# A change to a kernel

A Trainium2 kernel in Tile. Each change is traced through the code before it is run; then its result is given, and at the end why.

## The inputs

From the reference program:

~~~python
D_MODEL = 1024
BATCH = 1
SEQ = 1024
DEPTH = 1
SB_HEADS = 8
SB_HEAD_DIM = 64
SB_WIDTH = SB_HEADS * SB_HEAD_DIM
Q_BLOCK = 128
HG_HEADS = 4
HG_KEY_DIM = 128
HG_VAL_DIM = 128
HG_KEY_WIDTH = HG_HEADS * HG_KEY_DIM
HG_WIDTH = HG_HEADS * HG_VAL_DIM
HG_CHUNK = 64
MIX_WIDTH = SB_WIDTH + HG_WIDTH
FFN_HIDDEN = -(-8 * D_MODEL // (3 * 256)) * 256
IN_SIZES = (SB_WIDTH, SB_WIDTH, SB_WIDTH, HG_KEY_WIDTH, HG_KEY_WIDTH,
            HG_WIDTH, HG_WIDTH, D_MODEL, D_MODEL)
IN_WIDTH = sum(IN_SIZES)
EPS = 1e-6
kernel_name = "stickbreaking_hgrn2_gated_hybrid_block"
_drawn_inputs = setup_inputs
def setup_inputs(seed: int = 0) -> dict:
    key = jax.random.key(seed)
    ks = jax.random.split(key, 13)
    n = jax.random.normal
    f32 = jnp.float32
    return {
        "x": n(ks[0], (BATCH, SEQ, D_MODEL), f32),
        "norm1_g": 1.0 + 0.02 * n(ks[1], (DEPTH, D_MODEL), f32),
        "w_in": n(ks[2], (DEPTH, D_MODEL, IN_WIDTH), f32) * D_MODEL ** -0.5,
        "q_norm_g": 1.0 + 0.02 * n(ks[3], (DEPTH, SB_HEAD_DIM), f32),
        "k_norm_g": 1.0 + 0.02 * n(ks[4], (DEPTH, SB_HEAD_DIM), f32),
        "lb_table": 0.5 * n(ks[5], (DEPTH + 1, HG_KEY_WIDTH), f32),
        "hg_norm_g": 1.0 + 0.02 * n(ks[6], (DEPTH, HG_VAL_DIM), f32),
        "w_branch": n(ks[7], (DEPTH, MIX_WIDTH, D_MODEL), f32) * SB_WIDTH ** -0.5,
        "w_out": n(ks[8], (DEPTH, D_MODEL, D_MODEL), f32) * D_MODEL ** -0.5,
        "norm2_g": 1.0 + 0.02 * n(ks[9], (DEPTH, D_MODEL), f32),
        "w_ffn_gate": n(ks[10], (DEPTH, D_MODEL, FFN_HIDDEN), f32) * D_MODEL ** -0.5,
        "w_ffn_up": n(ks[11], (DEPTH, D_MODEL, FFN_HIDDEN), f32) * D_MODEL ** -0.5,
        "w_ffn_down": n(ks[12], (DEPTH, FFN_HIDDEN, D_MODEL), f32) * FFN_HIDDEN ** -0.5,
    }
def setup_inputs(seed=0):
    import zlib
    import numpy as np
    out = dict(_drawn_inputs(seed))
    spreads = {}
    factors = {'norm1_g': 3.997,
     'q_norm_g': 23.23,
     'k_norm_g': 32.13,
     'lb_table': 2.899,
     'hg_norm_g': 8.0,
     'norm2_g': 12.999}
    for name, (base, spread) in spreads.items():
        noise = np.random.default_rng([zlib.crc32(name.encode()), seed]).standard_normal(out[name].shape)
        drawn = base * np.exp(spread * noise) if base else spread * noise
        out[name] = __import__('jax').numpy.asarray(drawn.astype(out[name].dtype))
    for name, factor in factors.items():
        out[name] = (out[name] * factor).astype(out[name].dtype)
    return out
~~~

## The kernel

This version passes the check below. Parts that the changes do not touch are left out, as marked.

~~~python
from contextlib import ExitStack
import concourse.bass as bass
import concourse.tile as tile
from concourse import mybir
from concourse._compat import with_exitstack
from concourse.masks import make_identity
F32 = mybir.dt.float32
F32R = mybir.dt.float32r
I8 = mybir.dt.int8
U8 = mybir.dt.uint8
AF = mybir.ActivationFunctionType
ALU = mybir.AluOpType
PSUM = bass.MemoryType.PSUM
DRAM = bass.MemoryType.DRAM
P = 128
S = 1024
D = 1024
KT = D // P
HALF = 512
NFT = 22
NP = NFT // 2
EPS = 1e-6
NEG = -float(2.0**100)
LEVELS = [64, 32, 16, 8, 4, 2, 1]
GROUP = 3
ORDER = [1, 6, 2, 5, 7, 4, 3]
NGATE = 10
NT = 9
NA = 8
V_N1, V_N2, V_Q, V_K, V_HG, V_LB = 0, 8, 16, 17, 18, 19
V_W = 27
@with_exitstack
def hybrid_block(ctx: ExitStack, tc, xT, wi, wb, wo, wg, wu, wd, vec, outT):
    nc = tc.nc
    nc.scalar.preload_act_table_set("natural_log_exp_and_others")
    const = ctx.enter_context(tc.tile_pool(name="const", bufs=1))
    wpool = ctx.enter_context(tc.tile_pool(name="wpool", bufs=4))
    psum_st = ExitStack()
    psum = psum_st.enter_context(tc.tile_pool(name="psum", bufs=2, space=PSUM))
    dpool = ctx.enter_context(tc.tile_pool(name="dpool", bufs=1, space=DRAM))
    def bank(tag, bufs):
        return psum.tile([P, 512], F32, tag=tag, bufs=bufs, name=tag)
    def pj():
        return bank("pj", 2)
    def pz():
        return bank("z", 3)
    def pm():
        return bank("ms", 3)
    vt = const.tile([P, V_W], F32, name="vt")
    nc.sync.dma_start(vt, vec)
    def load_w(src, pool=None):
        t = (pool or wpool).tile([P, 1024], F32, tag="w", bufs=2, name="w32")
        nc.sync.dma_start(t, src)
        return t
    def split(src, pool=None, hi_eng="act", tags=("oh", "ol")):
        pool = pool or wpool
        hi = pool.tile([P, 512], F32R, tag=tags[0], name=tags[0])
        lo = pool.tile([P, 512], F32R, tag=tags[1], name=tags[1])
        if hi_eng == "pool":
            nc.gpsimd.tensor_scalar(hi, src, 1.0, 0.0, op0=ALU.mult, op1=ALU.add)
        else:
            nc.scalar.copy(hi, src)
        nc.vector.tensor_tensor(lo, src, hi.bitcast(F32), op=ALU.subtract)
        return hi, lo
    def get_w(src, hi_eng="act"):
        t = load_w(src)
        return [split(t[:, 512 * i:512 * i + 512], hi_eng=hi_eng) for i in range(2)]
    c1 = ExitStack()
    const1 = c1.enter_context(tc.tile_pool(name="const1", bufs=1, side="right"))
    ident = const1.tile([P, P], F32, name="ident")
    make_identity(nc, ident)
    ident_r = const1.tile([P, P], F32R, name="ident_r")
    nc.vector.tensor_copy(ident_r, ident)
    ones_r = const.tile([P, P], F32R, name="ones_r")
    bones_r = const1.tile([P, P], F32R, name="bones_r")
    mask_r = const1.tile([P, P], F32R, name="mask_r")
    eps_t = const.tile([P, 1], F32, name="eps_t")
    one_t = const.tile([P, 1], F32, name="one_t")
    qg = const.tile([P, 1], F32, name="qg")
    lb = const.tile([P, 4], F32, name="lb")
    omlb = const.tile([P, 4], F32, name="omlb")
    nomlb = const.tile([P, 4], F32, name="nomlb")
    lvl_mask = []
    nc.vector.memset(eps_t, EPS)
    nc.vector.memset(one_t, 1.0)
    with tc.tile_pool(name="setup", bufs=1) as sp:
        t = sp.tile([P, P], F32, tag="t", name="t")
        nc.vector.memset(t, 1.0)
        nc.vector.tensor_copy(ones_r, t)
        t2 = sp.tile([P, P], F32, tag="t2", name="t2")
        nc.vector.memset(t2, 0.0)
        nc.vector.memset(t2[0:64, 0:64], 1.0)
        nc.vector.memset(t2[64:128, 64:128], 1.0)
        nc.vector.tensor_copy(bones_r, t2)
        t3 = sp.tile([P, P], F32, tag="t3", name="t3")
        nc.gpsimd.memset(t3, NEG)
        nc.gpsimd.affine_select(
            out=t3, in_=t3, pattern=[[1, P]], compare_op=ALU.is_ge, fill=0.0,
            base=0, channel_multiplier=-1)
        nc.vector.tensor_copy(mask_r, t3)
        for m in LEVELS:
            mk = const1.tile([P, 4, 64 // m, m], I8, name=f"mk{m}")
            nc.gpsimd.memset(mk, 1.0)
            nc.gpsimd.affine_select(
                out=mk, in_=mk, pattern=[[0, 4], [-2 * m, 64 // m], [0, m]],
                compare_op=ALU.is_ge, fill=0.0, base=0, channel_multiplier=1)
            nc.gpsimd.affine_select(
                out=mk, in_=mk, pattern=[[0, 4], [2 * m, 64 // m], [0, m]],
                compare_op=ALU.is_ge, fill=0.0, base=m - 1, channel_multiplier=-1)
# ... lines 110 to 112 left out
        mx = sp.tile([P, 4], F32, tag="mx", name="mx")
        e0 = sp.tile([P, 4], F32, tag="e0", name="e0")
        e1 = sp.tile([P, 4], F32, tag="e1", name="e1")
# ... lines 116 to 125 left out
    def hs(h):
        return slice(h * HALF, (h + 1) * HALF)
    def mm3(out, w, kts, a, h, first=True, last=True):
        n = len(kts)
        for i, (kw, ka) in enumerate(kts):
            hi, lo = w[kw // 4]
            ws = slice(kw % 4 * P, (kw % 4 + 1) * P)
            nc.tensor.matmul(out, hi[:, ws], a[ka][0][:, hs(h)], start=first and i == 0, stop=False)
            nc.tensor.matmul(out, hi[:, ws], a[ka][1][:, hs(h)], start=False, stop=False)
            nc.tensor.matmul(out, lo[:, ws], a[ka][0][:, hs(h)], start=False,
                             stop=last and i == n - 1)
    full = [(k, k) for k in range(KT)]
    def rstd_of(dst, ss, n):
        nc.scalar.activation(dst, ss, AF.Ln, bias=eps_t, scale=1.0 / n)
        nc.scalar.activation(dst, dst, AF.Exp, scale=-0.5)
    def block_norm(src, gcol, dst, tmp):
        for h in range(2):
            ss = pm()
            for k in range(KT):
                sq = tmp.tile([P, HALF], F32, tag="sq", name="sq")
                sh = tmp.tile([P, HALF], F32R, tag="sqh", name="sqh")
                sl = tmp.tile([P, HALF], F32R, tag="sql", name="sql")
                nc.scalar.activation(sq, src[k][:, hs(h)], AF.Square)
                nc.gpsimd.tensor_scalar(sh, sq, 1.0, 0.0, op0=ALU.mult, op1=ALU.add)
                nc.vector.tensor_tensor(sl, sq, sh.bitcast(F32), op=ALU.subtract)
                nc.tensor.matmul(ss, ones_r, sh, start=k == 0, stop=False)
                nc.tensor.matmul(ss, ones_r, sl, start=False, stop=k == KT - 1)
            r = tmp.tile([P, HALF], F32, tag="rs", name="rs")
            rstd_of(r, ss, D)
            for k in range(KT):
                y = tmp.tile([P, HALF], F32, tag="sq", name="y")
                nc.vector.scalar_tensor_tensor(
                    y, src[k][:, hs(h)], vt[:, gcol + k:gcol + k + 1], r,
                    op0=ALU.mult, op1=ALU.mult)
                hi, lo = dst[k]
                nc.scalar.copy(hi[:, hs(h)], y)
                nc.vector.tensor_tensor(lo[:, hs(h)], y, hi[:, hs(h)].bitcast(F32),
                                        op=ALU.subtract)
    def a_set(pool):
        return [(pool.tile([P, S], F32R, name=f"ah{k}"), pool.tile([P, S], F32R, name=f"al{k}"))
                for k in range(KT)]
    o_d = [dpool.tile([P, S], F32, name=f"o_d{i}") for i in range(KT)]
    sig_d = [dpool.tile([P, S], F32, name=f"sig_d{i}") for i in range(2 * KT)]
    act_d = [dpool.tile([P, 4 * HALF], F32, name=f"act_d{i}") for i in range(NP)]
    h_d = [dpool.tile([P, S], F32, name=f"h_d{i}") for i in range(KT)]
    xst = ExitStack()
    xn = a_set(xst.enter_context(tc.tile_pool(name="xnp", bufs=1)))
    with tc.tile_pool(name="prep", bufs=1) as pp, tc.tile_pool(name="prept", bufs=3) as pt:
        x32 = [pp.tile([P, S], F32, name=f"x32_{k}") for k in range(KT)]
        for h in range(2):
            for k in range(KT):
                nc.sync.dma_start(x32[k][:, hs(h)], xT[k][:, hs(h)])
        block_norm(x32, V_N1, xn, pt)
    with ExitStack() as st1:
        stk = st1.enter_context(tc.tile_pool(name="stk", bufs=1))
        att = st1.enter_context(tc.tile_pool(name="att", bufs=3))
        hgp = st1.enter_context(tc.tile_pool(name="hgp", bufs=1))
        def sigmoid_parts(x, tmp, tag):
            a = tmp(tag)
            nc.scalar.activation(a, x, AF.Abs)
            nc.scalar.activation(a, a, AF.Exp, scale=-1.0)
            nc.scalar.activation(a, a, AF.Ln, bias=one_t)
            nc.vector.scalar_tensor_tensor(a, x, 0.0, a, op0=ALU.min, op1=ALU.subtract)
            nc.scalar.activation(a, a, AF.Exp)
            return a
        def proj(col):
            w = get_w(wi[col], "pool")
            for h in range(2):
                ps = pj()
                mm3(ps, w, full, xn, h)
                yield h, ps
        def att_in(j, out):
            nat = {}
            for nm, col, g in (("q", j, qg), ("k", 4 + j, vt[:, V_K:V_K + 1])):
                hi = stk.tile([P, S], F32R, tag="h" + nm, name="nat_hi")
                lo = stk.tile([P, S], F32R, tag="l" + nm, name="nat_lo")
                nat[nm] = (hi, lo)
                for h, ps in proj(col):
                    x = att.tile([P, HALF], F32, tag="aa", bufs=NA, name="qx")
                    nc.scalar.copy(x, ps)
                    sq = att.tile([P, HALF], F32, tag="aa", bufs=NA, name="qsq")
                    nc.scalar.activation(sq, x, AF.Square)
                    sh = att.tile([P, HALF], F32R, tag="th", bufs=2, name="qsh")
                    sl = att.tile([P, HALF], F32R, tag="tl", bufs=2, name="qsl")
                    nc.gpsimd.tensor_scalar(sh, sq, 1.0, 0.0, op0=ALU.mult, op1=ALU.add)
                    nc.vector.tensor_tensor(sl, sq, sh.bitcast(F32), op=ALU.subtract)
                    ss = pm()
                    nc.tensor.matmul(ss, bones_r, sh, start=True, stop=False)
                    nc.tensor.matmul(ss, bones_r, sl, start=False, stop=True)
                    rstd_of(sq, ss, 64)
                    nc.vector.scalar_tensor_tensor(x, x, g, sq, op0=ALU.mult, op1=ALU.mult)
                    nc.scalar.copy(hi[:, hs(h)], x)
                    nc.vector.tensor_tensor(lo[:, hs(h)], x, hi[:, hs(h)].bitcast(F32),
                                            op=ALU.subtract)
                    yield
            vx = stk.tile([P, S], F32, tag="vx", name="vx")
            for h, ps in proj(8 + j):
                nc.scalar.copy(vx[:, hs(h)], ps)
                yield
            out["nat"], out["vx"] = nat, vx
        def att_stack(data):
            nat = data["nat"]
            qs = [stk.tile([P, S], F32R, tag=f"qs{e}", name=f"qs{e}") for e in range(2)]
            ks = [[stk.tile([P, S], F32R, tag=f"ks{e}{i}", name=f"ks{e}{i}")
                   for i in range(2)] for e in range(2)]
            for e in range(2):
                for i in range(2):
                    nc.sync.dma_start(qs[e][64 * i:64 * i + 64].bitcast(F32),
                                      nat["q"][i][64 * e:64 * e + 64].bitcast(F32))
                for i in range(2):
                    for d in range(2):
# ... lines 237 to 239 left out
            vv = stk.tile([P, 8, 4, 64], F32R, tag="vv", name="vv")
# ... lines 241 to 251 left out
        def attention(j, data):
            qs, ks, vv = data["qs"], data["ks"], data["vv"]
            for sb in range(4):
                ot = att.tile([P, 256], F32, tag="ot", bufs=2, name="ot")
                for e in range(2):
                    wt = {}
                    for tb in (2 * sb, 2 * sb + 1):
# ... lines 259 to 261 left out
                        for c0, c1 in spans:
# ... lines 263 to 271 left out
                            a = att.tile([P, 512], F32, tag="aa", bufs=NA, name="aa")[:, :w]
# ... lines 273 to 276 left out
                            c = att.tile([P, 512], F32, tag="aa", bufs=NA, name="cc")[:, :w]
# ... lines 278 to 282 left out
                            y = att.tile([P, 512], F32, tag="ww", bufs=5, name="ww")[:, :w]
# ... lines 284 to 288 left out
                    for p in range(sb + 1):
# ... lines 290 to 299 left out
                        th = att.tile([P, 512], F32R, tag="th", bufs=2, name="th")
                        tl = att.tile([P, 512], F32R, tag="tl", bufs=2, name="tl")
# ... lines 302 to 313 left out
                    tmp = att.tile([P, 256], F32, tag="pvt", bufs=1, name="pvt")
# ... lines 315 to 318 left out
        def tl(tag, shape=(P, HALF), dt=F32, bufs=1):
            if tuple(shape) == (P, HALF) and tag[0] != "x":
                return hgp.tile(list(shape), dt, tag="t", bufs=NT, name=tag)
            return hgp.tile(list(shape), dt, tag=tag, bufs=bufs, name=tag)
        def hg_in(hd, xs, names):
            for nm in names:
                for h, ps in proj({"q": 12, "f": 16, "i": 20, "g": 24}[nm] + hd):
                    x = tl("x" + nm, bufs=2)
                    nc.scalar.copy(x, ps)
                    xs[nm, h] = x
                    yield
        def hgrn(hd, xs):
# ... lines 331 to 333 left out
            for h in range(2):
# ... lines 335 to 439 left out
                yield step
        def gate(i, tmp):
            for h, ps in proj(28 + i):
                x = tmp("xf", bufs=2)
                nc.scalar.copy(x, ps)
                s = sigmoid_parts(x, tmp, "sg")
                nc.sync.dma_start(sig_d[i][:, hs(h)], s)
                yield
        def chain(gens, n):
            for g in gens:
                for _ in g:
                    yield 1.0 / n
        def run(gens):
            prog = [0.0] * len(gens)
            live = set(range(len(gens)))
            while live:
                i = min(live, key=lambda k: prog[k])
                try:
                    prog[i] += next(gens[i])
                except StopIteration:
                    live.discard(i)
        pdat = [dict() for _ in range(4)]
        hdat = [dict() for _ in range(4)]
        run([chain([att_in(0, pdat[0]), hg_in(0, hdat[0], "fqi")], 12)])
        for u in range(4):
            att_stack(pdat[u])
            nxt = [hg_in(u, hdat[u], "g")]
            if u < 3:
                nxt += [att_in(u + 1, pdat[u + 1]), hg_in(u + 1, hdat[u + 1], "fqi")]
                n = 14
            else:
                nxt += [gate(i, tl) for i in range(NGATE)]
                n = 2 + 2 * NGATE
            run([attention(u, pdat[u]), hgrn(u, hdat[u]), chain(nxt, n)])
    c1.close()
    st2 = ExitStack()
    op_ = st2.enter_context(tc.tile_pool(name="opool", bufs=1, side="right", reuse_waits="tile"))
    mt = st2.enter_context(tc.tile_pool(name="mt", bufs=2, side="right", reuse_waits="tile"))
    oo = []
    for k in range(KT):
        t = mt.tile([P, S], F32, tag="ld", bufs=2, name="o32")
        nc.sync.dma_start(t, o_d[k])
        hi = op_.tile([P, S], F32R, name=f"oh{k}")
        lo = op_.tile([P, S], F32R, name=f"ol{k}")
        nc.scalar.copy(hi, t)
        nc.vector.tensor_tensor(lo, t, hi.bitcast(F32), op=ALU.subtract)
        oo.append((hi, lo))
    for i in range(NGATE, 2 * KT):
        for _ in gate(i, lambda t, bufs=2: mt.tile([P, HALF], F32, tag=t, bufs=2, name=t)):
            pass
    xst.close()
    mst = ExitStack()
    mx = a_set(mst.enter_context(tc.tile_pool(name="mxp", bufs=1, reuse_waits="tile")))
    for i in range(KT):
        w = get_w(wb[i])
        s0 = mt.tile([P, S], F32, tag="s0", bufs=1, name="s0")
        s1 = mt.tile([P, S], F32, tag="s1", bufs=1, name="s1")
        nc.sync.dma_start(s0, sig_d[i])
        nc.sync.dma_start(s1, sig_d[KT + i])
        for h in range(2):
            y0, y1 = pj(), pz()
            mm3(y0, w, full[:4], oo, h)
            mm3(y1, w, full[4:], oo, h)
            t0 = mt.tile([P, HALF], F32, tag="t0", name="t0")
            t1 = mt.tile([P, HALF], F32, tag="t1", name="t1")
            nc.vector.tensor_tensor(t0, y0, s0[:, hs(h)], op=ALU.mult)
            nc.vector.tensor_tensor(t1, y1, s1[:, hs(h)], op=ALU.mult)
            nc.vector.tensor_tensor(t0, t0, t1, op=ALU.add)
            nc.scalar.copy(mx[i][0][:, hs(h)], t0)
            nc.vector.tensor_tensor(mx[i][1][:, hs(h)], t0, mx[i][0][:, hs(h)].bitcast(F32),
                                    op=ALU.subtract)
    st2.close()
    fst = ExitStack()
    fpool = fst.enter_context(tc.tile_pool(name="fpool", bufs=1, side="right", reuse_waits="tile"))
    fop = {p: [None] * 4 for p in ORDER}
    rr = [fpool.tile([P, HALF], F32, name=f"rr{h}") for h in range(2)]
    def b_ops(blk, make):
        b11, b12, b21, b22 = blk
        make(1, b11)
        make(2, b21)
        make(3, b22)
        nc.vector.tensor_tensor(b22, b22, b12, op=ALU.subtract)
        make(7, b22)
        nc.vector.tensor_tensor(b12, b12, b11, op=ALU.subtract)
        make(5, b12)
        nc.gpsimd.tensor_tensor(b11, b22, b11, op=ALU.add)
        make(6, b11)
        nc.gpsimd.tensor_tensor(b21, b21, b11, op=ALU.subtract)
        make(4, b21)
    with tc.tile_pool(name="wot", bufs=4, reuse_waits="tile") as ot_:
        ss = [pm(), pm()]
        for i in range(4):
            blk = {}
            for e in range(2):
                k = i + 4 * e
                w = get_w(wo[k])
                for h in range(2):
                    xx = ot_.tile([P, HALF], F32, tag="xx", bufs=3, name="xx")
                    nc.sync.dma_start(xx, xT[k][:, hs(h)])
                    ps = pj()
                    mm3(ps, w, full, mx, h)
                    nc.vector.tensor_tensor(xx, ps, xx, op=ALU.add)
                    nc.sync.dma_start(h_d[k][:, hs(h)], xx)
                    y = ot_.tile([P, HALF], F32, tag="yy", name="yy")
                    nc.gpsimd.tensor_scalar(y, xx, vt[:, V_N2 + k:V_N2 + k + 1], None,
                                            op0=ALU.mult)
                    blk[e, h] = y
                    sq = ot_.tile([P, HALF], F32, tag="xx", bufs=3, name="sq")
                    nc.scalar.activation(sq, xx, AF.Square)
                    sh, sl = split(sq)
                    nc.tensor.matmul(ss[h], ones_r, sh, start=i == 0 and e == 0, stop=False)
                    nc.tensor.matmul(ss[h], ones_r, sl, start=False, stop=i == 3 and e == 1)
            def make(p, src):
                hi = fpool.tile([P, HALF], F32R, name=f"fh{p}_{i}")
                lo = fpool.tile([P, HALF], F32R, name=f"fl{p}_{i}")
                nc.scalar.copy(hi, src)
                nc.vector.tensor_tensor(lo, src, hi.bitcast(F32), op=ALU.subtract)
                fop[p][i] = (hi, lo)
            b_ops((blk[0, 0], blk[0, 1], blk[1, 0], blk[1, 1]), make)
        for h in range(2):
            rstd_of(rr[h], ss[h], D)
    mst.close()
    psum_st.close()
    psum2 = ctx.enter_context(tc.tile_pool(name="psum2", bufs=8, space=PSUM, reuse_waits="tile"))
    def fb():
        return psum2.tile([P, 512], F32, tag="f", name="f")
    def a_ops(pool, a11, a12, a21, a22):
        ops = {1: split(a11, pool)}
        s2 = pool.tile([P, 512], F32, tag="s2", bufs=2, name="s2")
        nc.gpsimd.tensor_tensor(a21, a11, a21, op=ALU.subtract)
        nc.gpsimd.tensor_tensor(s2, a22, a21, op=ALU.subtract)
        ops[6] = split(s2, pool)
        ops[2] = split(a12, pool)
        nc.gpsimd.tensor_tensor(a11, s2, a11, op=ALU.add)
        ops[5] = split(a11, pool)
        ops[7] = split(a21, pool)
        ops[4] = split(a22, pool)
        nc.gpsimd.tensor_tensor(a12, a12, s2, op=ALU.subtract)
        ops[3] = split(a12, pool)
        return ops
    def prod(out, a, bl, start):
        n = len(bl)
        for k in range(n):
            ws = slice(k * P, (k + 1) * P)
            nc.tensor.matmul(out, a[0][:, ws], bl[k][0], start=start and k == 0, stop=False, skip_group_check=True)
            nc.tensor.matmul(out, a[0][:, ws], bl[k][1], start=False, stop=False, skip_group_check=True)
            nc.tensor.matmul(out, a[1][:, ws], bl[k][0], start=False, stop=k == n - 1, skip_group_check=True)
    with ExitStack() as sta:
        wA = sta.enter_context(tc.tile_pool(name="wA", bufs=4, reuse_waits="tile"))
        fa = sta.enter_context(tc.tile_pool(name="fa", bufs=2, reuse_waits="tile"))
        def winograd(pool, src, p, c):
            ta, tb = load_w(src[p], pool), load_w(src[p + NP], pool)
            a = a_ops(pool, ta[:, :512], ta[:, 512:], tb[:, :512], tb[:, 512:])
            x, y, z = fb(), fb(), fb()
            p1 = fa.tile([P, HALF], F32, tag="p1", name="p1")
            prod(x, a[1], fop[1], True)
            nc.scalar.copy(p1, x)
            prod(y, a[6], fop[6], True)
            nc.vector.tensor_tensor(c[:, 1], y, p1, op=ALU.add)
            prod(x, a[2], fop[2], False)
            prod(z, a[5], fop[5], True)
            prod(y, a[7], fop[7], False)
            nc.vector.tensor_tensor(c[:, 3], y, p1, op=ALU.add)
            nc.vector.tensor_tensor(c[:, 3], z, c[:, 3], op=ALU.add)
            prod(y, a[4], fop[4], False)
            nc.vector.tensor_tensor(c[:, 2], y, p1, op=ALU.add)
            prod(z, a[3], fop[3], False)
            nc.vector.tensor_tensor(c[:, 1], z, c[:, 1], op=ALU.add)
            return x
        for p in range(NP):
            g = fa.tile([P, 4, HALF], F32, tag="g", name="g")
            x = winograd(wpool, wg, p, g)
            nc.vector.tensor_tensor(g[:, 0], x, rr[0], op=ALU.mult)
            for b in range(1, 4):
                nc.gpsimd.tensor_tensor(g[:, b], g[:, b], rr[b % 2], op=ALU.mult)
            nc.scalar.activation(g, g, AF.Silu)
            for b in range(4):
                nc.gpsimd.tensor_tensor(g[:, b], g[:, b], rr[b % 2], op=ALU.mult)
            c = fa.tile([P, 4, HALF], F32, tag="c", name="c")
            x = winograd(wA, wu, p, c)
            nc.vector.tensor_tensor(c[:, 0], x, g[:, 0], op=ALU.mult)
            for b in range(1, 4):
                nc.vector.tensor_tensor(c[:, b], c[:, b], g[:, b], op=ALU.mult)
            nc.sync.dma_start(act_d[p], c.rearrange("p b t -> p (b t)"))
    fst.close()
    wB = ctx.enter_context(tc.tile_pool(name="wB", bufs=3 * GROUP, reuse_waits="tile"))
    fB = ctx.enter_context(tc.tile_pool(name="fB", bufs=1, reuse_waits="tile"))
    hb = [fB.tile([P, S], F32, name=f"hb{k}") for k in range(KT)]
    acc1 = [fB.tile([P, HALF], F32, name=f"acc{d}") for d in range(4)]
    for g0 in range(0, NP, GROUP):
        ps_ = list(range(g0, min(g0 + GROUP, NP)))
        A, B = {o: {} for o in ORDER}, {o: {} for o in ORDER}
        raw = {}
        for p in ps_:
            ta = wB.tile([P, 1024], F32, tag="w", bufs=2 * GROUP + 2, name="w32")
            tb = wB.tile([P, 1024], F32, tag="w", bufs=2 * GROUP + 2, name="w32")
            nc.sync.dma_start(ta, wd[p])
            nc.sync.dma_start(tb, wd[p + NP])
            c = fB.tile([P, 4, HALF], F32, tag="c", bufs=GROUP + 1, name="c")
            nc.sync.dma_start(c.rearrange("p b t -> p (b t)"), act_d[p])
            raw[p] = (ta, tb, c)
        if g0 == 0:
            for k in range(KT):
                nc.sync.dma_start(hb[k], h_d[k])
        s2 = {}
        for o in ORDER:
            for p in ps_:
# ... lines 647 to 651 left out
                elif o == 6:
                    s2[p] = wB.tile([P, 512], F32, tag="s2", bufs=GROUP, name="s2")
                    t3 = wB.tile([P, 512], F32, tag="t3", bufs=GROUP, name="t3")
# ... lines 655 to 680 left out
        last = ps_[-1] == NP - 1
        X, Y, Z = {}, {}, {}
        def step(o, bank, start):
            for d in range(4):
                if start:
                    bank[d] = fb()
                for p in ps_:
                    hi, lo = A[o][p]
                    ws = slice(d * P, (d + 1) * P)
                    bh, bl = B[o][p]
                    nc.tensor.matmul(bank[d], hi[:, ws], bh, start=start and p == ps_[0],
                                     stop=False, skip_group_check=True)
                    nc.tensor.matmul(bank[d], hi[:, ws], bl, start=False, stop=False, skip_group_check=True)
                    nc.tensor.matmul(bank[d], lo[:, ws], bh, start=False,
                                     stop=p == ps_[-1], skip_group_check=True)
        def add(dst, src):
            nc.vector.tensor_tensor(dst, src, dst, op=ALU.add)
        step(1, X, True)
        for d in range(4):
            if g0 == 0:
                nc.vector.tensor_copy(acc1[d], X[d])
            else:
                add(acc1[d], X[d])
        if last:
            for d in range(4):
                for k, h in ((d, 1), (d + 4, 0), (d + 4, 1)):
                    nc.gpsimd.tensor_tensor(hb[k][:, hs(h)], hb[k][:, hs(h)], acc1[d], op=ALU.add)
        step(6, Y, True)
        for d in range(4):
            add(hb[d][:, hs(1)], Y[d])
        step(2, X, False)
        for d in range(4):
            add(hb[d][:, hs(0)], X[d])
            if last:
                nc.sync.dma_start(outT[d][:, hs(0)], hb[d][:, hs(0)])
        step(5, Z, True)
        for d in range(4):
            add(hb[d + 4][:, hs(1)], Z[d])
        step(7, Y, False)
        for d in range(4):
            add(hb[d + 4][:, hs(1)], Y[d])
            if last:
                nc.sync.dma_start(outT[d + 4][:, hs(1)], hb[d + 4][:, hs(1)])
        step(4, Y, False)
        for d in range(4):
            add(hb[d + 4][:, hs(0)], Y[d])
            if last:
                nc.sync.dma_start(outT[d + 4][:, hs(0)], hb[d + 4][:, hs(0)])
        step(3, Z, False)
        for d in range(4):
            add(hb[d][:, hs(1)], Z[d])
            if last:
                nc.sync.dma_start(outT[d][:, hs(1)], hb[d][:, hs(1)])
def _layout(inputs):
    import numpy as np
    def tiles(w):
        w = np.asarray(w)[0]
        k, n = w.shape
        return np.ascontiguousarray(
            w.reshape(k // P, P, n // P, P).transpose(2, 1, 0, 3)).reshape(n // P, P, k)
    g = {k: np.asarray(v) for k, v in inputs.items()}
    col = lambda v: np.ascontiguousarray(v.reshape(-1, P).T)
    vec = np.concatenate([
        col(g["norm1_g"][0]), col(g["norm2_g"][0]),
        np.concatenate([g["q_norm_g"][0]] * 2)[:, None],
        np.concatenate([g["k_norm_g"][0]] * 2)[:, None],
        g["hg_norm_g"][0][:, None], col(g["lb_table"][0]), col(g["lb_table"][1])], axis=1)
    return {
        "xT": np.ascontiguousarray(g["x"][0].T).reshape(KT, P, S),
        "wi": tiles(g["w_in"]), "wb": tiles(g["w_branch"]), "wo": tiles(g["w_out"]),
        "wg": tiles(g["w_ffn_gate"]), "wu": tiles(g["w_ffn_up"]),
        "wd": np.ascontiguousarray(g["w_ffn_down"][0]).reshape(NFT, P, D),
        "vec": np.ascontiguousarray(vec),
    }
def build(arrays):
    import concourse.bacc as bacc
    nc = bacc.Bacc("TRN2", target_bir_lowering=False, num_devices=1,
                   dynamic_dma_scratch_size=1024)
    args = [nc.dram_tensor(k, v.shape, F32, kind="ExternalInput").ap() for k, v in arrays.items()]
    args.append(nc.dram_tensor("outT", (KT, P, S), F32, kind="ExternalOutput").ap())
    with tile.TileContext(nc) as tc:
        hybrid_block(tc, *args)
    return nc
def kernel(**inputs):
    import numpy as np
    from concourse.bass_utils import run_bass_kernel_spmd
    arrays = _layout(inputs)
    nc = build(arrays)
    r = run_bass_kernel_spmd(nc, [arrays], core_ids=[0])
    out = np.asarray(r.results[0]["outT"]).reshape(D, S)
    return np.ascontiguousarray(out.T).reshape(1, S, D)
~~~

## The check

Each version is built for the chip and then run in the instruction-level simulator with its race detector on. The run must end, and the outputs must be finite and agree with the reference within bounds. A version can fail by a data race, a semaphore race, a deadlock, NaN or inf, wrong values, a read of memory that it has not written, or a refusal by the build. The simulator fills memory that was never written with NaN and refuses most reads of bytes that still belong to an earlier tile. Tile gives a tile its slot at its first write; tiles of one tag take their slots in the order in which the code first writes them, while other ready work may be reordered; a deadlock over slots is found when the kernel is built. The race detector takes semaphore waits and drains, with what follows from them, as order. Queue order serves between TensorE's matmuls and transposes, except in the row-tile case below; on another engine it does not order a compute instruction's write after an earlier compute instruction's read, whatever the distance. It also counts as data races, when nothing orders them, two engines on one PSUM bank and 32-partition quadrant, reads included; two matmuls from different row tiles of one tiling mode into one bank and quadrant; and two Pool instructions in which different Q7 cores both read or both write the same 16 partitions, the cores being counted from each operand's start partition. A wait on an engine's compute instruction covers its earlier compute instructions. Most reads of SBUF or PSUM bytes last written under another tensor's name are refused, padding included.

## Change 1, to the kernel above

~~~diff
--- before.py
+++ after.py
@@ -68,7 +68,6 @@
     c1 = ExitStack()
     const1 = c1.enter_context(tc.tile_pool(name="const1", bufs=1, side="right"))
     ident = const1.tile([P, P], F32, name="ident")
-    make_identity(nc, ident)
     ident_r = const1.tile([P, P], F32R, name="ident_r")
     nc.vector.tensor_copy(ident_r, ident)
     ones_r = const.tile([P, P], F32R, name="ones_r")
@@ -83,16 +82,15 @@
     lvl_mask = []
     nc.vector.memset(eps_t, EPS)
     nc.vector.memset(one_t, 1.0)
-    with tc.tile_pool(name="setup", bufs=1) as sp:
-        t = sp.tile([P, P], F32, tag="t", name="t")
-        nc.vector.memset(t, 1.0)
-        nc.vector.tensor_copy(ones_r, t)
+    def setup(sp):
+        make_identity(nc, ident)
+        nc.vector.tensor_copy(ident_r, ident)
         t2 = sp.tile([P, P], F32, tag="t2", name="t2")
         nc.vector.memset(t2, 0.0)
         nc.vector.memset(t2[0:64, 0:64], 1.0)
         nc.vector.memset(t2[64:128, 64:128], 1.0)
         nc.vector.tensor_copy(bones_r, t2)
-        t3 = sp.tile([P, P], F32, tag="t3", name="t3")
+        t3 = sp.tile([P, P], F32, tag="t2", name="t3")
         nc.gpsimd.memset(t3, NEG)
         nc.gpsimd.affine_select(
             out=t3, in_=t3, pattern=[[1, P]], compare_op=ALU.is_ge, fill=0.0,
@@ -138,29 +136,6 @@
     def rstd_of(dst, ss, n):
         nc.scalar.activation(dst, ss, AF.Ln, bias=eps_t, scale=1.0 / n)
         nc.scalar.activation(dst, dst, AF.Exp, scale=-0.5)
-    def block_norm(src, gcol, dst, tmp):
-        for h in range(2):
-            ss = pm()
-            for k in range(KT):
-                sq = tmp.tile([P, HALF], F32, tag="sq", name="sq")
-                sh = tmp.tile([P, HALF], F32R, tag="sqh", name="sqh")
-                sl = tmp.tile([P, HALF], F32R, tag="sql", name="sql")
-                nc.scalar.activation(sq, src[k][:, hs(h)], AF.Square)
-                nc.gpsimd.tensor_scalar(sh, sq, 1.0, 0.0, op0=ALU.mult, op1=ALU.add)
-                nc.vector.tensor_tensor(sl, sq, sh.bitcast(F32), op=ALU.subtract)
-                nc.tensor.matmul(ss, ones_r, sh, start=k == 0, stop=False)
-                nc.tensor.matmul(ss, ones_r, sl, start=False, stop=k == KT - 1)
-            r = tmp.tile([P, HALF], F32, tag="rs", name="rs")
-            rstd_of(r, ss, D)
-            for k in range(KT):
-                y = tmp.tile([P, HALF], F32, tag="sq", name="y")
-                nc.vector.scalar_tensor_tensor(
-                    y, src[k][:, hs(h)], vt[:, gcol + k:gcol + k + 1], r,
-                    op0=ALU.mult, op1=ALU.mult)
-                hi, lo = dst[k]
-                nc.scalar.copy(hi[:, hs(h)], y)
-                nc.vector.tensor_tensor(lo[:, hs(h)], y, hi[:, hs(h)].bitcast(F32),
-                                        op=ALU.subtract)
     def a_set(pool):
         return [(pool.tile([P, S], F32R, name=f"ah{k}"), pool.tile([P, S], F32R, name=f"al{k}"))
                 for k in range(KT)]
@@ -170,16 +145,52 @@
     h_d = [dpool.tile([P, S], F32, name=f"h_d{i}") for i in range(KT)]
     xst = ExitStack()
     xn = a_set(xst.enter_context(tc.tile_pool(name="xnp", bufs=1)))
-    with tc.tile_pool(name="prep", bufs=1) as pp, tc.tile_pool(name="prept", bufs=3) as pt:
-        x32 = [pp.tile([P, S], F32, name=f"x32_{k}") for k in range(KT)]
-        for h in range(2):
-            for k in range(KT):
-                nc.sync.dma_start(x32[k][:, hs(h)], xT[k][:, hs(h)])
-        block_norm(x32, V_N1, xn, pt)
+    wfirst = []
+    pre = ExitStack()
+    pp = pre.enter_context(tc.tile_pool(name="prep", bufs=1))
+    pt = pre.enter_context(tc.tile_pool(name="prept", bufs=3))
+    ones = pp.tile([P, P], F32, name="ones")
+    nc.vector.memset(ones, 1.0)
+    nc.vector.tensor_copy(ones_r, ones)
+    x32 = [pp.tile([P, S], F32, name=f"x32_{k}") for k in range(KT)]
+    for h in range(2):
+        for k in range(KT):
+            nc.sync.dma_start(x32[k][:, hs(h)], xT[k][:, hs(h)])
+        if h == 0:
+            raw = [load_w(wi[c]) for c in (0, 4)]
+    for h in range(2):
+        acc = pt.tile([P, HALF], F32, tag="acc", name="acc")
+        for k in range(KT):
+            if k == 0:
+                nc.scalar.activation(acc, x32[k][:, hs(h)], AF.Square)
+            else:
+                sq = pt.tile([P, HALF], F32, tag="sq", name="sq")
+                nc.scalar.activation(sq, x32[k][:, hs(h)], AF.Square)
+                nc.vector.tensor_tensor(acc, acc, sq, op=ALU.add)
+        ss = pm()
+        nc.tensor.matmul(ss, ones, acc, start=True, stop=True)
+        rstd_of(acc, ss, D)
+        if h == 0:
+            for t in raw:
+                wfirst.append([split(t[:, 512 * i:512 * i + 512], hi_eng="pool") for i in range(2)])
+        for k in range(KT):
+            y = pt.tile([P, HALF], F32, tag="sq", name="y")
+            g = vt[:, V_N1 + k:V_N1 + k + 1]
+            if k in (2, 5, 7):
+                nc.gpsimd.tensor_scalar(y, x32[k][:, hs(h)], g, None, op0=ALU.mult)
+                nc.gpsimd.tensor_tensor(y, y, acc, op=ALU.mult)
+            else:
+                nc.vector.scalar_tensor_tensor(y, x32[k][:, hs(h)], g, acc, op0=ALU.mult,
+                                               op1=ALU.mult)
+            hi, lo = xn[k]
+            nc.scalar.copy(hi[:, hs(h)], y)
+            nc.vector.tensor_tensor(lo[:, hs(h)], y, hi[:, hs(h)].bitcast(F32), op=ALU.subtract)
+    setup(pp)
+    pre.close()
     with ExitStack() as st1:
-        stk = st1.enter_context(tc.tile_pool(name="stk", bufs=1))
-        att = st1.enter_context(tc.tile_pool(name="att", bufs=3))
-        hgp = st1.enter_context(tc.tile_pool(name="hgp", bufs=1))
+        stk = st1.enter_context(tc.tile_pool(name="stk", bufs=1, reuse_waits="tile"))
+        att = st1.enter_context(tc.tile_pool(name="att", bufs=3, reuse_waits="tile"))
+        hgp = st1.enter_context(tc.tile_pool(name="hgp", bufs=1, reuse_waits="tile"))
         def sigmoid_parts(x, tmp, tag):
             a = tmp(tag)
             nc.scalar.activation(a, x, AF.Abs)
@@ -194,30 +205,40 @@
                 ps = pj()
                 mm3(ps, w, full, xn, h)
                 yield h, ps
+        def qk_half(x, g, hi, lo, h):
+            sq = att.tile([P, HALF], F32, tag="aa", bufs=NA, name="qsq")
+            nc.scalar.activation(sq, x, AF.Square)
+            sh = att.tile([P, HALF], F32R, tag="th", bufs=2, name="qsh")
+            sl = att.tile([P, HALF], F32R, tag="tl", bufs=2, name="qsl")
+            nc.gpsimd.tensor_scalar(sh, sq, 1.0, 0.0, op0=ALU.mult, op1=ALU.add)
+            nc.vector.tensor_tensor(sl, sq, sh.bitcast(F32), op=ALU.subtract)
+            ss = pm()
+            nc.tensor.matmul(ss, bones_r, sh, start=True, stop=False)
+            nc.tensor.matmul(ss, bones_r, sl, start=False, stop=True)
+            rstd_of(sq, ss, 64)
+            nc.vector.scalar_tensor_tensor(x, x, g, sq, op0=ALU.mult, op1=ALU.mult)
+            nc.scalar.copy(hi[:, hs(h)], x)
+            nc.vector.tensor_tensor(lo[:, hs(h)], x, hi[:, hs(h)].bitcast(F32), op=ALU.subtract)
         def att_in(j, out):
-            nat = {}
-            for nm, col, g in (("q", j, qg), ("k", 4 + j, vt[:, V_K:V_K + 1])):
-                hi = stk.tile([P, S], F32R, tag="h" + nm, name="nat_hi")
-                lo = stk.tile([P, S], F32R, tag="l" + nm, name="nat_lo")
-                nat[nm] = (hi, lo)
-                for h, ps in proj(col):
-                    x = att.tile([P, HALF], F32, tag="aa", bufs=NA, name="qx")
-                    nc.scalar.copy(x, ps)
-                    sq = att.tile([P, HALF], F32, tag="aa", bufs=NA, name="qsq")
-                    nc.scalar.activation(sq, x, AF.Square)
-                    sh = att.tile([P, HALF], F32R, tag="th", bufs=2, name="qsh")
-                    sl = att.tile([P, HALF], F32R, tag="tl", bufs=2, name="qsl")
-                    nc.gpsimd.tensor_scalar(sh, sq, 1.0, 0.0, op0=ALU.mult, op1=ALU.add)
-                    nc.vector.tensor_tensor(sl, sq, sh.bitcast(F32), op=ALU.subtract)
-                    ss = pm()
-                    nc.tensor.matmul(ss, bones_r, sh, start=True, stop=False)
-                    nc.tensor.matmul(ss, bones_r, sl, start=False, stop=True)
-                    rstd_of(sq, ss, 64)
-                    nc.vector.scalar_tensor_tensor(x, x, g, sq, op0=ALU.mult, op1=ALU.mult)
-                    nc.scalar.copy(hi[:, hs(h)], x)
-                    nc.vector.tensor_tensor(lo[:, hs(h)], x, hi[:, hs(h)].bitcast(F32),
-                                            op=ALU.subtract)
-                    yield
+            nat, gain = {}, {"q": qg, "k": vt[:, V_K:V_K + 1]}
+            for nm in "qk":
+                nat[nm] = (stk.tile([P, S], F32R, tag="h" + nm, name="nat_hi"),
+                           stk.tile([P, S], F32R, tag="l" + nm, name="nat_lo"))
+            if j == 0:
+                order = [(nm, h) for h in range(2) for nm in "qk"]
+                ws = dict(zip("qk", wfirst))
+            else:
+                order = [(nm, h) for nm in "qk" for h in range(2)]
+                ws = {}
+            for nm, h in order:
+                if nm not in ws:
+                    ws[nm] = get_w(wi[j if nm == "q" else 4 + j], "pool")
+                ps = pj()
+                mm3(ps, ws[nm], full, xn, h)
+                x = att.tile([P, HALF], F32, tag="aa", bufs=NA, name="qx")
+                nc.scalar.copy(x, ps)
+                qk_half(x, gain[nm], nat[nm][0], nat[nm][1], h)
+                yield
             vx = stk.tile([P, S], F32, tag="vx", name="vx")
             for h, ps in proj(8 + j):
                 nc.scalar.copy(vx[:, hs(h)], ps)
@@ -473,8 +494,8 @@
             run([attention(u, pdat[u]), hgrn(u, hdat[u]), chain(nxt, n)])
     c1.close()
     st2 = ExitStack()
-    op_ = st2.enter_context(tc.tile_pool(name="opool", bufs=1, side="right", reuse_waits="tile"))
-    mt = st2.enter_context(tc.tile_pool(name="mt", bufs=2, side="right", reuse_waits="tile"))
+    op_ = st2.enter_context(tc.tile_pool(name="opool", bufs=1, side="right"))
+    mt = st2.enter_context(tc.tile_pool(name="mt", bufs=2, side="right"))
     oo = []
     for k in range(KT):
         t = mt.tile([P, S], F32, tag="ld", bufs=2, name="o32")
@@ -510,9 +531,11 @@
                                     op=ALU.subtract)
     st2.close()
     fst = ExitStack()
-    fpool = fst.enter_context(tc.tile_pool(name="fpool", bufs=1, side="right", reuse_waits="tile"))
+    fpool = fst.enter_context(tc.tile_pool(name="fpool", bufs=1, side="right"))
     fop = {p: [None] * 4 for p in ORDER}
     rr = [fpool.tile([P, HALF], F32, name=f"rr{h}") for h in range(2)]
+    def ft(dt, name):
+        return fpool.tile([P, HALF], dt, tag="f", bufs=56, name=name)
     def b_ops(blk, make):
         b11, b12, b21, b22 = blk
         make(1, b11)
@@ -530,28 +553,31 @@
         ss = [pm(), pm()]
         for i in range(4):
             blk = {}
+            def tmp(name):
+                if i < 3:
+                    return ft(F32, name)
+                return ot_.tile([P, HALF], F32, tag="x", bufs=7, name=name)
             for e in range(2):
                 k = i + 4 * e
                 w = get_w(wo[k])
                 for h in range(2):
-                    xx = ot_.tile([P, HALF], F32, tag="xx", bufs=3, name="xx")
+                    xx = tmp("xx")
                     nc.sync.dma_start(xx, xT[k][:, hs(h)])
                     ps = pj()
                     mm3(ps, w, full, mx, h)
                     nc.vector.tensor_tensor(xx, ps, xx, op=ALU.add)
                     nc.sync.dma_start(h_d[k][:, hs(h)], xx)
-                    y = ot_.tile([P, HALF], F32, tag="yy", name="yy")
+                    y = tmp("yy")
                     nc.gpsimd.tensor_scalar(y, xx, vt[:, V_N2 + k:V_N2 + k + 1], None,
                                             op0=ALU.mult)
                     blk[e, h] = y
-                    sq = ot_.tile([P, HALF], F32, tag="xx", bufs=3, name="sq")
+                    sq = tmp("sq")
                     nc.scalar.activation(sq, xx, AF.Square)
                     sh, sl = split(sq)
                     nc.tensor.matmul(ss[h], ones_r, sh, start=i == 0 and e == 0, stop=False)
                     nc.tensor.matmul(ss[h], ones_r, sl, start=False, stop=i == 3 and e == 1)
             def make(p, src):
-                hi = fpool.tile([P, HALF], F32R, name=f"fh{p}_{i}")
-                lo = fpool.tile([P, HALF], F32R, name=f"fl{p}_{i}")
+                hi, lo = ft(F32R, "fh"), ft(F32R, "fl")
                 nc.scalar.copy(hi, src)
                 nc.vector.tensor_tensor(lo, src, hi.bitcast(F32), op=ALU.subtract)
                 fop[p][i] = (hi, lo)
@@ -585,11 +611,12 @@
             nc.tensor.matmul(out, a[0][:, ws], bl[k][1], start=False, stop=False, skip_group_check=True)
             nc.tensor.matmul(out, a[1][:, ws], bl[k][0], start=False, stop=k == n - 1, skip_group_check=True)
     with ExitStack() as sta:
-        wA = sta.enter_context(tc.tile_pool(name="wA", bufs=4, reuse_waits="tile"))
+        wA = sta.enter_context(tc.tile_pool(name="wA", bufs=6, reuse_waits="tile"))
         fa = sta.enter_context(tc.tile_pool(name="fa", bufs=2, reuse_waits="tile"))
-        def winograd(pool, src, p, c):
+        def left(pool, src, p):
             ta, tb = load_w(src[p], pool), load_w(src[p + NP], pool)
-            a = a_ops(pool, ta[:, :512], ta[:, 512:], tb[:, :512], tb[:, 512:])
+            return a_ops(pool, ta[:, :512], ta[:, 512:], tb[:, :512], tb[:, 512:])
+        def winograd(a, c):
             x, y, z = fb(), fb(), fb()
             p1 = fa.tile([P, HALF], F32, tag="p1", name="p1")
             prod(x, a[1], fop[1], True)
@@ -606,17 +633,22 @@
             prod(z, a[3], fop[3], False)
             nc.vector.tensor_tensor(c[:, 1], z, c[:, 1], op=ALU.add)
             return x
+        ag = left(wpool, wg, 0)
         for p in range(NP):
-            g = fa.tile([P, 4, HALF], F32, tag="g", name="g")
-            x = winograd(wpool, wg, p, g)
+            g = fa.tile([P, 4, HALF], F32, tag="g", bufs=1, name="g")
+            au = left(wA, wu, p)
+            x = winograd(ag, g)
             nc.vector.tensor_tensor(g[:, 0], x, rr[0], op=ALU.mult)
             for b in range(1, 4):
                 nc.gpsimd.tensor_tensor(g[:, b], g[:, b], rr[b % 2], op=ALU.mult)
-            nc.scalar.activation(g, g, AF.Silu)
+            for b in range(4):
+                nc.scalar.activation(g[:, b], g[:, b], AF.Silu)
             for b in range(4):
                 nc.gpsimd.tensor_tensor(g[:, b], g[:, b], rr[b % 2], op=ALU.mult)
-            c = fa.tile([P, 4, HALF], F32, tag="c", name="c")
-            x = winograd(wA, wu, p, c)
+            c = fa.tile([P, 4, HALF], F32, tag="c", bufs=1, name="c")
+            if p + 1 < NP:
+                ag = left(wpool, wg, p + 1)
+            x = winograd(au, c)
             nc.vector.tensor_tensor(c[:, 0], x, g[:, 0], op=ALU.mult)
             for b in range(1, 4):
                 nc.vector.tensor_tensor(c[:, b], c[:, b], g[:, b], op=ALU.mult)
@@ -626,8 +658,7 @@
     fB = ctx.enter_context(tc.tile_pool(name="fB", bufs=1, reuse_waits="tile"))
     hb = [fB.tile([P, S], F32, name=f"hb{k}") for k in range(KT)]
     acc1 = [fB.tile([P, HALF], F32, name=f"acc{d}") for d in range(4)]
-    for g0 in range(0, NP, GROUP):
-        ps_ = list(range(g0, min(g0 + GROUP, NP)))
+    for g0, ps_ in ((0, [0, 1]), (2, [2, 3, 4]), (5, [5, 6, 7]), (8, [8, 9, 10])):
         A, B = {o: {} for o in ORDER}, {o: {} for o in ORDER}
         raw = {}
         for p in ps_:
@@ -699,12 +730,11 @@
         for d in range(4):
             if g0 == 0:
                 nc.vector.tensor_copy(acc1[d], X[d])
+            elif not last:
+                add(acc1[d], X[d])
             else:
-                add(acc1[d], X[d])
-        if last:
-            for d in range(4):
                 for k, h in ((d, 1), (d + 4, 0), (d + 4, 1)):
-                    nc.gpsimd.tensor_tensor(hb[k][:, hs(h)], hb[k][:, hs(h)], acc1[d], op=ALU.add)
+                    add(hb[k][:, hs(h)], X[d])
         step(6, Y, True)
         for d in range(4):
             add(hb[d][:, hs(1)], Y[d])
@@ -731,6 +761,10 @@
             add(hb[d][:, hs(1)], Z[d])
             if last:
                 nc.sync.dma_start(outT[d][:, hs(1)], hb[d][:, hs(1)])
+        if g0 == 5:
+            for d in range(4):
+                for k, h in ((d, 1), (d + 4, 0), (d + 4, 1)):
+                    nc.gpsimd.tensor_tensor(hb[k][:, hs(h)], hb[k][:, hs(h)], acc1[d], op=ALU.add)
 def _layout(inputs):
     import numpy as np
     def tiles(w):
~~~

### Trace

1. The hunks in order.
 - Setup, top: `make_identity(nc, ident)` goes from its old place; `ident` and `ident_r` stay in `const1`.
 - Setup body: it becomes `def setup(sp)`; the identity and a copy into `ident_r` go in; `t` goes; `t3` takes tag `t2`.
 - `block_norm` is deleted and its work written inline, with `acc`, `ones`, and `wfirst` from columns 0 and 4; `setup(pp)` runs after it.
 - `stk`, `att`, `hgp` gain `reuse_waits="tile"`; `opool`, `mt`, `fpool` lose it.
 - `att_in` is split into `qk_half`, with another order for `j == 0`.
 - `fpool` gets one tag `f` with 56 slots, shared with temporaries for i < 3; `ot_` gets tag `x` with 7.
 - `wA` goes to 6 buffers; `left` is hoisted; `g` and `c` have one buffer; Silu goes by block.
 - The last stage regroups to 2, 3, 3, 3; `acc1` is folded in after group 5.

2. The identity. The lines after the change, in code order, are `ident = const1.tile(...)`, `ident_r = const1.tile(...)`, then `nc.vector.tensor_copy(ident_r, ident)`. That copy is a context line of the first hunk: it carries no minus sign. Who writes `ident` before it? The former writer was `make_identity(nc, ident)`, removed two lines above. The new writer is inside `setup`, which is only defined here and is called by `setup(pp)` after the whole first norm. Between `const1.tile` and the copy there is no write under the name `ident`. The copy therefore reads 128 x 128 fp32 values that nobody has written.

3. Could ordering rescue that copy? Dependencies run from earlier accesses to later ones. For `ident` the copy is the first access in code order, so the later `make_identity` is a write after a read and must come after it, not before. The second `nc.vector.tensor_copy(ident_r, ident)` inside `setup` does overwrite `ident_r` with right values, so the final result would be unharmed. The first read still takes place, on every schedule. `const1` is the first user of its right-side space in the printed code, and the tile has had no first write that would give it a slot. This is a read of memory never written.

4. The rest of `setup`. `ones_r` is still written, from `ones` in `prep`, before any later use. `t3` on tag `t2` with one slot is first written after `nc.vector.tensor_copy(bones_r, t2)`, the last reader of `t2`; the slot rotation orders it. `bones_r` and the masks are made before `att_in` is run. `lb` and `qg` come from lines partly left out; `vt` is loaded before them in any case.

5. The first norm. For h = 0, k = 0 Square writes all of `acc`; k = 1 to 7 add `sq` into it. `nc.tensor.matmul(ss, ones, acc, start=True, stop=True)` has both operands fp32, 128 x 128 against 128 x 512, one 2 KiB bank. Every column of `acc` is written first. `rstd_of(acc, ss, D)` rewrites `acc` after the matmul has read it, a tracked dependency. The Pool pair for k in 2, 5, 7 reads SBUF only and both instructions start at partition 0, so each Q7 core meets its own partitions. Every half of `xn` is written.

6. `wfirst`. `raw` takes both `w` slots; the splits take 2 x 2 pairs, exactly the 4 slots of `oh` and `ol` in `wpool`. Is there a slot cycle? In `att_in(0)` the order is q0, k0, q1, k1, all of which use these pairs, and only then `proj(8)` asks for new ones. The next pair waits for q1's matmuls, which depend on nothing later. The chain runs `att_in` before `hg_in`, so it closes without a cycle. Columns 0 and 4 agree with `j` and `4 + j`.

7. The 56 slots of tag `f`. Each i < 3 writes 12 temporaries and 14 operand tiles. After i = 0 and 1, 52 tiles have been written, of which 28 stay. At i = 2 there are 28 + 12 live, then at most 42 + 12 = 54, under 56. At i = 3 the temporaries are in `ot_` and 56 operands remain, exactly the slots. In `ot_`, 4 `yy` tiles live until `b_ops`, leaving 3 for `xx` and `sq`. The matching `xx` readers (h_d store, scale, Square) come before its reuse, so this advances.

8. The hoisted `left`. `a_ops` writes pairs in order 1, 6, 2, 5, 7, 4, 3, and `winograd` consumes 1, 6, 2, 5, 7, 4, 3. With 4 slots in `wpool` the fifth pair waits for product 1, whose operands are ready. In `wA` the seventh pair waits for product 1 of `winograd(au, c)`; that needs products of `ag`, not that pair. `ag` for p + 1 is written after the readers of `ag` for p in code order. For p = 10 the guard `p + 1 < NP` stops it. `g` with one slot is rewritten only after the last `c[:, b]` multiply reads it, and no step of `winograd(ag, g)` for the next p is needed by that multiply.

9. The last stage. Groups [0, 1], [2, 3, 4], [5, 6, 7], [8, 9, 10] cover 11 pairs once. `acc1` is set at g0 = 0 and grows at 2 and 5; after group 5 it is added into the three destinations per d. In group 8, `add(hb[k][:, hs(h)], X[d])` adds that group's product 1 directly, so each total has product 1 of all four groups once. `X` then goes on with `step(2, X, False)`, added to `hs(0)` of `hb[d]` as formerly. These adds are on VectorE with one PSUM input, within what the Trainium skill's PSUM page allows (at most one PSUM tensor input).

10. Weighing. The remaining places close in steps 4 to 9. The fault of steps 2 and 3 does not depend on a schedule: the retained `nc.vector.tensor_copy(ident_r, ident)` stands before the only writer of `ident`. It also comes near the very start of the run, so it is met before anything else. The values are overwritten later, so wrong output is not the form it takes; the read itself should be refused, as a read of unwritten memory, whether while building or simulating.

Verdict before the run: it reads memory that it has not written, or goes out of bounds (chance of passing: 3 in 100).

### Result

The version read memory that it had not written, or went out of bounds.

~~~text
RuntimeError: Attempt to read data for sbuf tensor ident_72 (id: 7) accessed memory that's uninitialized
~~~

## Trying a fix

Steps 2 and 3 found this fault. `ident_72` is the tile `ident`, read by the retained top-level `nc.vector.tensor_copy(ident_r, ident)`. The repair drops that copy, since the one in `setup` follows `make_identity` and keeps the identity deferred as intended.

~~~diff
--- before.py
+++ after.py
@@ -70,5 +70,4 @@
     ident = const1.tile([P, P], F32, name="ident")
     ident_r = const1.tile([P, P], F32R, name="ident_r")
-    nc.vector.tensor_copy(ident_r, ident)
     ones_r = const.tile([P, P], F32R, name="ones_r")
     bones_r = const1.tile([P, P], F32R, name="bones_r")
~~~

After the patch the first access to `ident` is the write by `make_identity` in `setup`, and the only copy into `ident_r` follows it, before `att_in` and `att_stack` run. No tile or space is added. The early refusal may have hidden a second fault, such as one in the hoisted `left`; steps 6 to 9 count such faults as closed, so a pass is likely. Chance of passing: 82 in 100.

The patched version passed the check.

The pass confirms that dropping the early copy cures the fault: the unwritten read is gone, and `setup` still fills `ident_r` after `make_identity`. No order is added and nothing of the change is given up. The run, which was not on a chip, passed all hunks together, so it proves none of them alone, the slots of tag `f` and the hoisted `left` included.

## Why change 1 failed

The rule, from the check's text, is that a version can fail by a read of memory that it has not written, and this copy's read is one. A write that comes later in code order is a write after that read, so it cannot be moved ahead of it. In the passing kernel `make_identity(nc, ident)` stood before the copy and wrote what it reads.

On a chip (not run) the early copy would put leftover bytes into `ident_r`. No printed line reads `ident_r` before `setup` rewrites it, and the two copies write the same tile in tracked order, so from the printed code only the checker objects.

The trace in hindsight. The verdict before the run was right. Steps 2 and 3 decided it, and both hold. The counts of step 7 hold too: two rounds of 12 + 14 tiles make 52, and at i = 2 the 28 kept operands, 12 temporaries and 14 new operands make 54, under 56. Step 4 rests partly on left-out lines for `lb` and `qg`. The first result settled the doubt over `ident`; the patched version then passed with the regrouping, the hoisting and the slots of steps 5 to 9 in place.

To carry over. When an initialiser is moved to a later point, as into a function called later, check each remaining reader of that tile, context lines of the diff included, for one that now comes before the first write.
